# A change to a kernel

A Trainium2 kernel in raw Bass. Each change is traced through the code before it is run; then its result is given, and at the end why.

## The inputs

From the reference program:

~~~python
D_MODEL = 1024
BATCH = 1
SEQ = 1024
DEPTH = 2
DEC_BATCH = 1
DEC_SEQ = 32
PAST_LEN = 2048
CHUNK = 64
A_HEADS = 4
A_HEAD_DIM = 64
A_WIDTH = A_HEADS * A_HEAD_DIM
A_CHUNK = 128
B_HEADS = 8
B_KV_HEADS = 2
HEAD_DIM = 64
B_WIDTH = B_HEADS * HEAD_DIM
B_KV_WIDTH = B_KV_HEADS * HEAD_DIM
IDX_HEADS = 4
IDX_DIM = 64
TOPK_MAX = 256
Q_BLOCK = 128
ROPE_THETA = 10000.0
C_GROUPS = 4
C_WIDTH = 256
CONV_WIDTH = 31
MIX_WIDTH = A_WIDTH + B_WIDTH + C_WIDTH
D_FF = -(-(8 * D_MODEL) // (3 * 256)) * 256
N_MOD = 6
EPS = 1e-6
IN_SIZES = (2 * A_WIDTH, B_WIDTH, B_KV_WIDTH, B_KV_WIDTH, IDX_HEADS * IDX_DIM, IDX_DIM, IDX_HEADS, 2 * C_WIDTH)
N_IN = 2 * A_WIDTH + B_WIDTH + 2 * B_KV_WIDTH + IDX_HEADS * IDX_DIM + IDX_DIM + IDX_HEADS + 2 * C_WIDTH
kernel_name = 'hybrid_streaming_encoder_step'
_drawn_inputs = setup_inputs
def setup_inputs(seed: int = 0) -> dict:
    key = jax.random.key(seed)
    kk = jax.random.split(key, 26)
    nrm = lambda k, shape, s: jax.random.normal(k, shape, jnp.float32) * s
    return {
        'x_prompt': nrm(kk[0], (BATCH, SEQ, D_MODEL), 1.0),
        'x_sample': nrm(kk[1], (DEC_BATCH, DEC_SEQ, D_MODEL), 1.0),
        'cache_k': nrm(kk[2], (DEPTH, DEC_BATCH, PAST_LEN, B_KV_HEADS, HEAD_DIM), 1.0),
        'cache_v': nrm(kk[3], (DEPTH, DEC_BATCH, PAST_LEN, B_KV_HEADS, HEAD_DIM), 1.0),
        'cache_kidx': nrm(kk[4], (DEPTH, DEC_BATCH, PAST_LEN, IDX_DIM), 1.0),
        'state_conv': nrm(kk[5], (DEPTH, DEC_BATCH, CONV_WIDTH - 1, C_WIDTH), 0.5),
        'c_prompt': nrm(kk[6], (BATCH, D_MODEL), 1.0),
        'c_sample': nrm(kk[7], (DEC_BATCH, D_MODEL), 1.0),
        'w_ada': nrm(kk[8], (DEPTH, D_MODEL, N_MOD * D_MODEL), 0.5 * D_MODEL ** -0.5),
        'b_ada': nrm(kk[9], (DEPTH, N_MOD * D_MODEL), 0.01),
        'g_norm1': 1.0 + nrm(kk[10], (DEPTH, D_MODEL), 0.01),
        'g_norm2': 1.0 + nrm(kk[11], (DEPTH, D_MODEL), 0.01),
        'w_in': nrm(kk[12], (DEPTH, D_MODEL, N_IN), D_MODEL ** -0.5),
        'w_spatial': nrm(kk[13], (DEPTH, A_HEADS, A_CHUNK, A_CHUNK), A_CHUNK ** -0.5),
        'b_spatial': 1.0 + nrm(kk[14], (DEPTH, A_HEADS, A_CHUNK), 0.1),
        'w_dw': nrm(kk[15], (DEPTH, CONV_WIDTH, C_WIDTH), CONV_WIDTH ** -0.5),
        'b_dw': nrm(kk[16], (DEPTH, C_WIDTH), 0.01),
        'g_cnorm': 1.0 + nrm(kk[17], (DEPTH, C_WIDTH), 0.01),
        'w_out': nrm(kk[18], (DEPTH, MIX_WIDTH, D_MODEL), MIX_WIDTH ** -0.5),
        'w_gate': nrm(kk[19], (DEPTH, D_MODEL, D_FF), D_MODEL ** -0.5),
        'w_up': nrm(kk[20], (DEPTH, D_MODEL, D_FF), D_MODEL ** -0.5),
        'w_down': nrm(kk[21], (DEPTH, D_FF, D_MODEL), D_FF ** -0.5),
        'g_final': 1.0 + nrm(kk[22], (D_MODEL,), 0.01),
    }
def setup_inputs(seed=0):
    import zlib
    import numpy as np
    out = dict(_drawn_inputs(seed))
    spreads = {}
    factors = {'b_ada': 3.325,
     'g_norm1': 4.915,
     'g_norm2': 8.0,
     'b_spatial': 3.802,
     'b_dw': 8.0,
     'g_cnorm': 8.0,
     'g_final': 5.646}
    for name, (base, spread) in spreads.items():
        noise = np.random.default_rng([zlib.crc32(name.encode()), seed]).standard_normal(out[name].shape)
        drawn = base * np.exp(spread * noise) if base else spread * noise
        out[name] = __import__('jax').numpy.asarray(drawn.astype(out[name].dtype))
    for name, factor in factors.items():
        out[name] = (out[name] * factor).astype(out[name].dtype)
    return out
~~~

## The kernel

This version passes the check below. Parts that the changes do not touch are left out, as marked.

~~~python
from contextlib import ExitStack
import numpy as np
import concourse.bass as bass
from concourse import mybir
ALU = mybir.AluOpType
ACT = mybir.ActivationFunctionType
AX = mybir.AxisListType
F32 = mybir.dt.float32
F32R = mybir.dt.float32r
BF16 = mybir.dt.bfloat16
U32 = mybir.dt.uint32
P = 128
D = 1024
KD = D // P
SEQ, DEC, PAST = 1024, 32, 2048
TOK = SEQ + DEC
NT, TW = 3, TOK // 3
DEPTH = 2
# ... lines 19 to 49 left out
ORDER = [u for i in range(-1, QB) for u in
         [("L", n) for n, x in enumerate(L_UNITS) if x[0] == i + 1] + [("S", n) for n, x in enumerate(S_UNITS) if x[0] == i]]
PAIRS = (0, 4, 6)
PLACE = {u: PAIRS[at % 3] for at, u in enumerate(ORDER)}
IN_PLACE_BEFORE = {u: ORDER[at - 3] for at, u in enumerate(ORDER) if at >= 3}
# ... lines 55 to 71 left out
LN_EXP = "natural_log_exp_and_others"
# ... lines 73 to 77 left out
TILE = TOK * 4
ADA_PE, ADA_DVE = 3, 1
ADA_FIRST = 4 * (ADA_PE + ADA_DVE)
# ... lines 81 to 83 left out
    def __init__(self, sem, per_layer, first=0):
        self.sem, self.per_layer, self.first = sem, per_layer, first
    def at(self, l, n):
        assert not isinstance(n, int) or isinstance(l, int) or n + self.first > 0
        return l * self.per_layer + (n + self.first)
def build(nc, a, o):
    a, o = dict(a), dict(o)
    with ExitStack() as ctx:
        def signal(name, per_layer, first=0):
            return Signal(ctx.enter_context(nc.semaphore(name)), per_layer, first)
        base = nc.sbuf_base + (-nc.sbuf_base) % 64
        end = nc.sbuf_usable_end
        def place(name, off, shape, dt):
            size = int(np.prod(shape[1:])) * (2 if dt == BF16 else 4)
            assert base + off + size <= end, (name, base + off + size - end)
            return nc.alloc_sbuf_tensor_at(name, shape, dt, offset=base + off)
        X_O = 0
        H_O = X_O + KD * TILE
        RING_O = H_O + 2 * KD * TILE
        R_O = RING_O + 5 * 4096
        x = place("x", X_O, [P, KD, TOK], F32)
        h_hi = place("h_hi", H_O, [P, KD, TOK], F32R)
        h_lo = place("h_lo", H_O + KD * TILE, [P, KD, TOK], F32R)
        mix = place("mix", H_O, [P, KD, TOK], F32)
        W_O = H_O + KD * TILE
        vaug = place("vaug", W_O, [P, QB + 1, 2, P], F32)
        PT_O = W_O + (QB + 1) * 2 * P * 4
        vnat = place("vnat", PT_O, [P, QB + 1, P], F32)
        gv = place("gv", X_O, [P, 2, TOK], F32)
        gu = place("gu", X_O + 2 * TILE, [P, 2, TOK], F32)
        hp = place("hp", X_O + 4 * TILE, [P, 2, HPW], F32)
        cy = place("cy", X_O + 4 * TILE, [P, 2, TOK], F32)
        sg = place("sg", X_O + 4 * TILE + 2 * HPW * 4, [P, TOK], F32)
        wsp = place("wsp", X_O + 5 * TILE + 2 * HPW * 4, [P, 4, P], F32)
        assert X_O + 5 * TILE + 2 * HPW * 4 + 2048 <= H_O
# ... lines 119 to 125 stand in the diff
        hT = place("hT", R_O, [P, 2, HPB, CB], F32)
        CW_O = R_O + 2 * HPW * 4
# ... lines 128 to 134 stand in the diff
        SC_O = R_O + 9 * TILE
        score = place("score", SC_O, [P, SC_AT[-1]], F32)
# ... lines 137 to 142 stand in the diff
        st_tmp = place("st_tmp", Z_O + ZB, [P, TOK], F32)
        rank = place("rank", Z_O, [P, SEQ], F32)
        rank_samp = place("rank_samp", SC_O, [P, SAMPLE_KEYS], F32)
        CS_O = Z_O + 2 * ZB
        cossin = place("cossin", CS_O, [P, 2, TOK], F32)
        negmax = place("negmax", CS_O, [P, 8, P], F32R)
        recip = place("recip", CS_O + 4096, [64, 2, 512], F32)
        ada_later = [place(f"ada_later{s}", o, [P, D], F32)
                     for s, o in enumerate((X_O, X_O + 4096, X_O + 4 * TILE + 2 * HPW * 4))]
        ada_prod = [place(f"ada_prod{s}", X_O + 8192 + s * 4096, [P, D], F32) for s in range(2)]
        w_ada = [place(f"w_ada{s}", CS_O + s * 4096, [P, D], F32) for s in range(2)]
# ... lines 154 to 162 stand in the diff
        a_lo = place("a_lo", R_O + GROUPS[0] * TILE, [P, GROUPS[0], TOK], F32R)
        silu = place("silu", R_O + 2 * GROUPS[0] * TILE, [P, TOK], F32)
        act_f = place("act_f", R_O + (2 * GROUPS[0] + 1) * TILE, [P, TOK], F32)
        at = [CS_O + 2 * TILE]
        def small(name, shape, dt):
            t = place(name, at[0], shape, dt)
            at[0] += int(np.prod(shape[1:])) * (2 if dt == BF16 else 4)
            at[0] += -at[0] % 32
            return t
        vec = small("vec", [P, V_COLS], F32)
        con = small("con", [P, C_COLS], F32)
        q_samp = small("q_samp", [P, 4 * DEC], F32)
        qi_samp = small("qi_samp", [P, 2 * DEC], F32)
        ones_r = small("ones_r", [P, P], F32R)
        neg_ident = small("neg_ident", [P, 4, P], BF16)
        neg_fold = small("neg_fold", [DEC, 4, DEC], BF16)
        notsel_diag = small("notsel_diag", [P, P], BF16)
        fold = small("fold", [P, DEC], F32)
        wsel = small("wsel", [P, DEC], F32)
        wcol = small("wcol", [P, 1], F32)
        wi = small("wi", [P, QB + 1, 4], F32)
        cond_in = small("cond_in", [P, KD, 2], F32)
        cond = small("cond", [P, KD, 2], F32)
        mod_raw = small("mod_raw", [P, 2, 48], F32)
        mod = small("mod", [P, 6, KD, 2], F32)
        gain = small("gain", [P, 2, KD, 2], F32)
        eps = small("eps", [P, 1], F32)
        cond_row = small("cond_row", [P, 2, D], F32)
        smax2 = small("smax2", [P, 2, 2, 8], F32)
        smax_s = small("smax_s", [P, 2, N_SL + 1], F32)
        probs = [small(f"probs{s}", [P, 2, 512], F32) for s in range(2)]
# ... lines 194 to 203 left out
        ps = ctx.enter_context(nc.psum_tensor("ps", [P, 8, 512], F32))
# ... lines 205 to 207 left out
        def tiles3(bank):
            return ps[:, bank:bank + NT, 0:TW]
        def as3(ap):
# ... lines 211 to 217 left out
        DMA = 16
# ... lines 219 to 222 left out
        vec_loaded = signal("vec_loaded", DMA)
# ... lines 224 to 228 left out
        ada0_row = signal("ada0_row", 0)
        ada0_turned = signal("ada0_turned", 0)
# ... lines 231 to 236 left out
        ada_used = signal("ada_used", 48, 2)
# ... lines 238 to 240 left out
        sumsq_ready = signal("sumsq_ready", 2)
        rms_summed = signal("rms_summed", 2)
        rstd_ready = signal("rstd_ready", 2)
# ... lines 244 to 324 left out
        DOTS = [(n, i, c, min(512, (i + 1) * P - c), hp) for n, i in enumerate(SEARCHED)
# ... lines 326 to 328 left out
        def settle(eng):
            eng.sem_inc(carried.sem, 1)
# ... lines 331 to 333 left out
        def _(sp):
# ... lines 335 to 338 left out
            sp.dma_start(w_ada0[0][:], a["w_ada"][DEPTH - 1, 4 * ADA_PE:ADA_FIRST].rearrange("m p k -> p m k")).then_inc(ada0_loaded[0].sem, 16)
            for l in range(DEPTH):
# ... lines 341 to 344 left out
                def load_ada(m, slot):
                    sp.wait_ge(ada_used.sem, ada_used.at(l, m - 1))
# ... lines 347 to 350 left out
                if l:
                    sp.wait_ge(ada_used.sem, ada_used.at(l, 0))
                settle(sp)
                sp.dma_start(vec[:], a["vec"][l]).then_inc(vec_loaded.sem, 16)
# ... lines 355 to 411 left out
                if l == 0:
                    for m in range(ADA_FIRST, 48):
# ... lines 414 to 416 left out
                        sp.dma_start(ada_later[n % ADA_SLOTS][:], a["w_ada"][DEPTH - 1, m]).then_inc(later_loaded[n % ADA_SLOTS].sem, 16)
# ... lines 418 to 436 left out
                for g, nf in enumerate(GROUPS):
# ... lines 438 to 452 left out
            for i in range(KD):
                sp.wait_ge(h_hi_ready.sem, h_hi_ready.at(DEPTH, i + 1))
                sp.dma_start(o["y"][:, i], hf[i % 2][:]).then_inc(y_stored[i % 2].sem, 16)
            for s in range(2):
                sp.wait_ge(y_stored[s].sem, KD // 2 * 16)
            for done in (ki_stored, kv_stored, av_stored, conv_stored):
                sp.wait_ge(done.sem, done.at(DEPTH, 0))
        @block.gpsimd
        def _(pool):
            for l in range(DEPTH):
# ... lines 463 to 488 left out
                        nc.gpsimd.affine_select(out=wsp[:], in_=wsp[:], compare_op=ALU.is_ge, fill=0.0, base=0,
                                                pattern=[[0, 4], [1, P]], channel_multiplier=-1).then_inc(wsp_masked.sem, 1)
                    if j - 2 in (S_CG0, S_CG1):
                        m = (S_CG0, S_CG1).index(j - 2)
                        pool.wait_ge(z_act.sem, z_act.at(l, COPIED.index(j - 2) + 1))
                        for dst, t0, n in ((HP0, 0, SEQ), (HPS, SEQ, DEC)):
                            last = nc.gpsimd.tensor_tensor(hp[:, m, dst:dst + n], hp[:, m, dst:dst + n], sg[:, t0:t0 + n], ALU.mult)
                        last.then_inc(hp_ready.sem, 1)
                rotate(6)
                rotate(7)
                split_lo(FIRST_OUT, 0)
                pool.wait_ge(w_used.sem, w_used.at(l, IN_STRIPS))
                nc.gpsimd.memset(vaug[:, :, :, HD:P], 1.0).then_inc(vaug_ones.sem, 1)
                if l == 0:
                    for n in range(48 - ADA_FIRST):
                        m = ADA_FIRST + n
                        pool.wait_ge(later_loaded[n % ADA_SLOTS].sem, (n // ADA_SLOTS + 1) * 16)
                        w = ada_later[n % ADA_SLOTS]
                        if n >= 2:
                            pool.wait_ge(later_used.sem, n - 1)
                        for c, dst in enumerate((ada_prod[n % 2], w)):
                            last = nc.gpsimd.tensor_tensor(dst[:], w[:], cond_row[:, c, :], ALU.mult)
                        last.then_inc(later_times.sem, 1)
                split_lo(FIRST_OUT + 1, 1)
                with pool.Fori(0, (STRIPS - FIRST_OUT - 2) // 2) as n:
                    for e in range(2):
                        split_lo(n * 2 + (FIRST_OUT + 2 + e), e)
        @block.scalar
        def _(act):
            def power(dst, src, exponent, bias, scale, view=lambda v: v):
                nc.scalar.activation(view(dst), src, ACT.Ln, bias=bias, scale=scale)
                act.drain()
# ... lines 521 to 533 stand in the diff
                        if kk >= 2:
                            act.wait_ge(y_stored[kk % 2].sem, 16 * (kk // 2))
                        nc.scalar.mul(hf[kk % 2][:], xn[kk % 2][:], con[:, C_GF + kk:C_GF + kk + 1])\
                            .then_inc(h_hi_ready.sem, 1)
                        continue
                    if kk >= 2:
                        act.wait_ge(h_ready.sem, h_ready.at(l, c0 + kk - 1))
                    if kk == 0 and which == 0:
                        act.wait_ge(mod_ready.sem, mod_ready.at(l, 1))
                    for c, (t0, t1) in enumerate(((0, SEQ), (SEQ, TOK))):
                        nc.scalar.activation(hf[kk % 2][:, t0:t1], xn[kk % 2][:, t0:t1], ACT.Identity,
                                             bias=mod[:, 3 * which, kk, c:c + 1], scale=gain[:, which, kk, c:c + 1])
                    act.drain()
                    nc.scalar.copy(h_hi[:, kk, :], hf[kk % 2][:]).then_inc(h_hi_ready.sem, 1)
            def split_hi(l, j, slot):
                act.wait_ge(w_loaded.sem, w_loaded.at(l, (j + 1) * 16))
                if isinstance(j, int) and j == FIRST_OUT:
                    act.wait_ge(w_used.sem, w_used.at(l, j))
                else:
                    act.wait_ge(w_used.sem, w_used.at(l, j - 1))
                nc.scalar.copy(w_hi[slot][:], w_raw[:]).then_inc(w_hi_ready.sem, 1)
            def square_fed(l, kk, n, e):
                act.wait_ge(x_fed.sem, x_fed.at(l, n))
                act.wait_ge(sq_taken.sem, sq_taken.at(l, kk + (KD - 1)))
                square(kk, e)
            act.wait_ge(const_loaded.sem, 32)
            nc.scalar.activation(cond[:], cond_in[:], ACT.Silu).then_inc(cond_ready.sem, 1)
            def ada_row_out(n):
                act.wait_ge(ada0_pe.sem, n + 1)
                if n >= 2:
                    act.wait_ge(ada0_turned.sem, n - 1)
                nc.scalar.copy(ada_row[n % 2][:], ps[0:2, n % 2, :]).then_inc(ada0_row.sem, 1)
            for n in range(ADA_PE):
                act.dma_start(w_ada0[1 + n][:], a["w_ada0"][4 * n:4 * n + 4].rearrange("m p k -> p m k")).then_inc(ada0_loaded[1 + n].sem, 16)
            act.wait_ge(consts_made.sem, 1)
            act.wait_ge(x_loaded.sem, 16)
            for kk in range(KD):
                if kk >= 2:
                    act.wait_ge(sq_taken.sem, kk - 1)
                square(kk, kk % 2)
            act.wait_ge(row_loaded.sem, 16)
# ... lines 575 to 580 stand in the diff
                split_hi(l, 1, 1)
                n_dots = 0
                def relu_step(n, heads, w):
                    act.wait_ge(dots_ready.sem, dots_ready.at(l, n + 1))
                    if 2 <= n < N_DOTS + 2:
                        act.wait_ge(relu_taken.sem, relu_taken.at(l, n - 1))
                    nc.scalar.activation(relu[n % 2][:, 0:heads, 0:w], ps[:, 6:6 + heads, 0:w], ACT.Relu).then_inc(relu_ready.sem, 1)
                def count(step, scores):
                    act.wait_ge(cand_ready.sem, cand_ready.at(l, step + 1))
                    for n in scores:
                        rows = P if n < PSRCH else DEC
                        last = nc.scalar.activation(notsel[0:rows, SC_AT[n]:SC_AT[n + 1]],
                                                    score[0:rows, SC_AT[n]:SC_AT[n + 1]], ACT.Sign, scale=-1.0,
                                                    bias=s_cand[0:rows, n:n + 1].bitcast(F32),
                                                    accum_out=s_cnt[0:rows, n:n + 1])
                    last.then_inc(counted.sem, 1)
                def square_centred(s):
                    act.wait_ge(st_cent.sem, st_cent.at(l, s + 1))
                    if s:
                        act.wait_ge(st_done.sem, st_done.at(l, s))
                    for src, tmp, _ in stat_parts(s):
                        last = nc.scalar.activation(tmp, src, ACT.Square)
                    last.then_inc(st_sq.sem, 1)
                def deviation(s):
                    act.wait_ge(st_var.sem, st_var.at(l, s + 1))
                    for _, tmp, var in stat_parts(s):
                        nc.scalar.activation(tmp, var, ACT.Ln, bias=eps[:, 0:1], scale=1.0)
                    act.drain()
                    for _, tmp, _ in stat_parts(s):
                        last = nc.scalar.activation(tmp, tmp, ACT.Exp, scale=-0.5)
                    last.then_inc(st_rstd.sem, 1)
                searched = 0
                for j in range(IN_STRIPS):
                    bank = strip_bank(j)
                    if j == S_KIW:
                        act.wait_ge(w_used.sem, w_used.at(l, j + 1))
                        nc.scalar.copy(as3(wiT[64:68, :]), ps[64:68, bank:bank + NT, 0:TW]).then_inc(wi_rows.sem, 1)
                    if j in COPIED:
# ... lines 619 to 626 left out
                        elif j in (S_CG0, S_CG1):
                            if j == S_CG1:
                                act.wait_ge(hp_ready.sem, hp_ready.at(l, 1))
                            nc.scalar.activation(as3(sg[:]), tiles3(bank), ACT.Sigmoid).then_inc(z_act.sem, 1)
                        elif j == S_V:
                            nc.scalar.copy(as3(vT[:]), tiles3(bank)).then_inc(z_act.sem, 1)
                        else:
                            dst = {S_AV0: gv[:, 0, :], S_AV1: gv[:, 1, :], S_AU0: gu[:, 0, :], S_AU1: gu[:, 1, :]}[j]
                            nc.scalar.activation(as3(dst), tiles3(bank), ACT.Gelu).then_inc(z_act.sem, 1)
                    if j + 2 <= FIRST_OUT - 1:
                        split_hi(l, j + 2, j % 2)
                    if j == S_AU1:
                        nc.scalar.preload_act_table_set(LN_EXP)
# ... lines 640 to 680 left out
                for t, (i, kb) in enumerate(S_UNITS):
# ... lines 682 to 689 left out
                    if l == 0 and 0 <= t - ADA_FROM < 48 - ADA_FIRST:
                        n = t - ADA_FROM
                        act.wait_ge(later_times.sem, n + 1)
                        for c, src in enumerate((ada_prod[n % 2], ada_later[n % ADA_SLOTS])):
                            last = nc.scalar.activation(src[:], src[:], ACT.Copy, accum_out=mod_raw[:, c, ADA_FIRST + n:ADA_FIRST + n + 1])
# ... lines 695 to 698 left out
                for t, (c, w) in enumerate(SAMPLE_CHUNKS):
# ... lines 700 to 721 left out
                for g, nf in enumerate(GROUPS):
                    with act.Fori(0, nf) as f:
# ... lines 724 to 726 left out
                        nc.scalar.activation(as3(silu[:]), tiles3(0), ACT.Silu).then_inc(silu_ready.sem, 1)
# ... lines 728 to 740 left out
            act.wait_ge(x_fed.sem, x_fed.at(DEPTH, 0))
            norm(DEPTH, 0, final=True)
        @block.tensor
        def _(pe):
            def rms(l, which):
                pe.wait_ge(sumsq_ready.sem, sumsq_ready.at(l, which + 1))
                for t in range(NT):
                    last = nc.tensor.matmul(ps[:, 3 + t, 0:TW], ones, sumsq[:, t * TW:(t + 1) * TW],
                                            start=True, stop=True)
                last.then_inc(rms_summed.sem, 1)
            def strip(l, j, slot, bank, nk, hi, lo, k_ready=None, beside=None):
                pe.wait_ge(w_ready.sem, w_ready.at(l, j + 1))
                for kk in range(nk):
                    if k_ready is not None:
                        pe.wait_ge(k_ready[0].sem, k_ready[0].at(l, k_ready[1] + kk + 1))
                    for p, (wt, mv) in enumerate(((w_hi, hi), (w_hi, lo), (w_lo, hi))):
                        for t in range(NT):
                            last = nc.tensor.matmul(ps[:, bank + t, 0:TW], wt[slot][:, kk, :],
                                                    mv[:, kk, t * TW:(t + 1) * TW],
                                                    start=(kk == 0 and p == 0), stop=(kk == nk - 1 and p == 2))
                    if kk == nk - 1:
                        last.then_inc(w_used.sem, 1)
                    if beside is not None:
                        beside(kk)
            pe.wait_ge(const_loaded.sem, 32)
            pe.wait_ge(cond_ready.sem, 1)
            pe.wait_ge(consts_made.sem, 1)
            def turn_ada(n):
                pe.wait_ge(ada0_row.sem, n + 1)
                for e in range(4):
                    m = 4 * n + e
                    last = nc.tensor.matmul(ps[:, 7, 2 * m:2 * m + 2], ada_row[n % 2][:, e * P:(e + 1) * P], ident[0:2, 0:2],
                                            start=True, stop=True)
                last.then_inc(ada0_turned.sem, 1)
            for n in range(ADA_PE):
                pe.wait_ge(ada0_loaded[1 + n].sem, 16)
                if n >= 2:
                    pe.wait_ge(ada0_row.sem, n - 1)
                for kk in range(KD):
                    last = nc.tensor.matmul(ps[0:2, n % 2, :], cond[:, kk, :],
                                            w_ada0[1 + n][:, :, kk * P:(kk + 1) * P],
                                            start=(kk == 0), stop=(kk == KD - 1))
# ... lines 783 to 791 stand in the diff
                        pe.wait_ge(relu_ready.sem, relu_ready.at(l, n))
                    for e in range(2):
                        r = slice(64 * e, 64 * e + 64)
                        last = nc.tensor.matmul(ps[:, 6 + e, 0:w], qi[r, pr, i * P:(i + 1) * P], ki[r, c:c + w], start=True, stop=True)
                    last.then_inc(dots_ready.sem, 1)
                def sample_dots(c):
                    w = samp_chunks[c][1]
                    pe.wait_ge(relu_ready.sem, relu_ready.at(l, N_DOTS + c))
                    if c == 0:
                        pe.wait_ge(kic_loaded.sem, kic_loaded.at(l, 32))
                    settle(pe)
                    for e in range(2):
                        r = slice(64 * e, 64 * e + 64)
                        keys = kic[r, 512 * c:512 * c + 512] if c < 4 else ki[r, SEQ:TOK]
                        last = nc.tensor.matmul(ps[r, 6, 0:w], qi_samp[r, :], keys, start=True, stop=True)
                    last.then_inc(dots_ready.sem, 1)
                def sample_sum(c):
                    w = samp_chunks[c][1]
                    pe.wait_ge(relu_ready.sem, relu_ready.at(l, N_DOTS + c + 1))
                    if c >= 1:
                        pe.wait_ge(samp_taken.sem, samp_taken.at(l, c))
                    nc.tensor.matmul(ps[0:DEC, 7, 0:w], wsel[:], relu[(N_DOTS + c) % 2][:, 0, 0:w],
                                     start=True, stop=True).then_inc(samp_sum.sem, 1)
                def convolve(n):
                    m, group = n // 8, n // 2
                    pe.wait_ge(cw_loaded[n % CONV_SLOTS].sem, cw_loaded[n % CONV_SLOTS].at(l, (n // CONV_SLOTS + 1) * 16))
                    if n % 8 == 0:
                        pe.wait_ge(hp_turned.sem, hp_turned.at(l, m + 1))
                    if n == 0:
                        pe.wait_ge(samp_taken.sem, samp_taken.at(l, 5))
                    if n % 2 == 0 and group >= 2:
                        pe.wait_ge(conv_taken.sem, conv_taken.at(l, group - 1))
# ... lines 824 to 980 left out
                for c, (c0, w) in enumerate(SAMPLE_CHUNKS):
# ... lines 982 to 1025 left out
                        for n in range(2):
                            vals = vcache[:, c0 // P + kb, n, :] if c0 < PAST else vaug[0:DEC, QB, n, :]
                            last = nc.tensor.matmul(ps[:, 3 + n, 0:P], vals, probs[(N_S + t) % 2][0:rows, n, kb * P:(kb + 1) * P],
                                                    start=(c0 + kb == 0), stop=(c0 >= PAST))
                    last.then_inc(pv_used.sem, 1)
                for t in range(N_SS):
                    sst(t)
                    if t >= 1:
                        spv(t - 1)
                spv(N_SS - 1)
                pe.wait_ge(o_taken.sem, o_taken.at(l, QB + 1))
                for j in range(2):
                    strip(l, FIRST_OUT + j, j, 3 * j, KD, m_hi, m_lo, (m_ready, 0) if j == 0 else None)
                with pe.Fori(1, KD // 2) as d:
                    for e in range(2):
                        pe.wait_ge(x_mixed.sem, x_mixed.at(l, d * 2 + (e - 1)))
                        strip(l, d * 2 + (FIRST_OUT + e), e, 3 * e, KD, m_hi, m_lo)
                rms(l, 1)
                for g, nf in enumerate(GROUPS):
                    with pe.Fori(0, nf) as f:
                        for e, taken in enumerate((silu_ready, act_ready)):
                            pe.wait_ge(x_fed.sem, x_fed.at(l, KD * g))
                            pe.wait_ge(taken.sem, taken.at(l, f + G_BLOCK[g]))
                            strip(l, f * 2 + (G_STRIP[g] + e), e, 3 * e, KD, h_hi, h_lo,
                                  (h_ready, KD) if (g, e) == (0, 0) else None)
                    with pe.Fori(0, KD // 2) as d:
                        for e in range(2):
                            pe.wait_ge(x_fed.sem, x_fed.at(l, d * 2 + (KD * g + e - 1)))
                            strip(l, d * 2 + (G_STRIP[g] + 2 * nf + e), e, 3 * e, nf, a_hi, a_lo,
                                  (a_ready, G_BLOCK[g]) if e == 0 else None)
            rms(DEPTH, 0)
        @block.vector
# ... lines 1058 to 1071 stand in the diff
                        nc.vector.tensor_tensor(xn[kk % 2][:], x[:, kk, :], rstd[:], ALU.mult).then_inc(xn_ready.sem, 1)
                    if kk >= 1 and not final:
                        dve.wait_ge(h_hi_ready.sem, h_hi_ready.at(l, c0 + kk))
                        nc.vector.tensor_tensor(h_lo[:, kk - 1, :], hf[(kk - 1) % 2][:], h_hi[:, kk - 1, :].bitcast(F32),
                                                ALU.subtract).then_inc(h_ready.sem, 1)
            def add_square(value, e):
                dve.wait_ge(sq_ready.sem, value)
                nc.vector.tensor_tensor(sumsq[:], sumsq[:], sq[e][:], ALU.add).then_inc(sq_taken.sem, 1)
                dve.drain()
            def modulate(w, m):
                for c in range(2):
                    last = nc.vector.scalar_tensor_tensor(out=junk[:] if c == 0 else w, in0=w, scalar=1.0,
                                                          in1=cond_row[:, c, :], op0=ALU.mult, op1=ALU.mult,
                                                          accum_out=mod_raw[:, c, bass.ds(m, 1)])
                return last
            def next_layer(l, f, c):
                slot = c % 2
                dve.wait_ge(ada_loaded[slot].sem, ada_loaded[slot].at(l, (f + (c // 2 + 1)) * 16))
                modulate(w_ada[slot][:], f * 2 + c).then_inc(ada_used.sem, 1)
                dve.drain()
            def modulation(l, which, s0, s1):
                b_ada = vec[:, V_BADA + KD * s0:V_BADA + KD * s1].rearrange("p (s k) -> p s k", k=KD)
                for c in range(2):
                    nc.vector.tensor_tensor(mod[:, s0:s1, :, c], mod_raw[:, c, KD * s0:KD * s1].rearrange("p (s k) -> p s k", k=KD),
                                            b_ada, ALU.add)
                dve.drain()
                g0 = (V_G1, V_G2)[which]
                for c in range(2):
                    last = nc.vector.scalar_tensor_tensor(out=gain[:, which, :, c], in0=mod[:, 3 * which + 1, :, c],
                                                          scalar=1.0, in1=vec[:, g0:g0 + KD], op0=ALU.add, op1=ALU.mult)
                last.then_inc(mod_ready.sem, 1)
            dve.wait_ge(const_loaded.sem, 32)
            nc.vector.memset(eps[:], EPS)
            nc.vector.memset(score[:], 0.0)
            nc.vector.memset(s_cnt[:], 0.0)
            nc.vector.memset(w_raw[:], 0.0)
            nc.vector.tensor_copy(ones_r[:], ones)
            for b in range(4):
                nc.vector.tensor_scalar(neg_ident[:, b, :], ident, -BIG, None, ALU.mult)
                nc.vector.tensor_scalar(neg_fold[:, b, :], ident[0:DEC, 0:DEC], -BIG, None, ALU.mult)
                nc.vector.tensor_copy(fold[DEC * b:DEC * (b + 1), :], ident[DEC * b:DEC * (b + 1), DEC * b:DEC * (b + 1)])
            nc.vector.tensor_copy(notsel_diag[:], con[:, C_NSD:C_NSD + P])
            dve.drain()
            dve.sem_inc(consts_made.sem, 1)
            for passed in (x_fed, w_ready, w_used, w_used, silu_ready, act_ready):
                dve.sem_inc(passed.sem, 1)
            dve.wait_ge(x_loaded.sem, 16)
            nc.vector.memset(sumsq[:], 0.0)
# ... lines 1120 to 1134 stand in the diff
                norm(l, 0)
                def rotate(bank, rows, dst, before):
                    z = ps[0:rows, bank:bank + NT, 0:TW]
                    nc.vector.tensor_tensor(as3(dst), z, as3(cos[0:rows, :]), ALU.mult)
                    if before is not None:
                        dve.wait_ge(before[0].sem, before[0].at(l, before[1]))
                    nc.vector.stream_shuffle(as3(swapped[0:rows, :]), z, swap_pairs).then_inc(z_rot.sem, 1)
                def count(out_col, n, scalar, compare):
                    rows = P if n < NSRCH - 1 else DEC
                    nc.vector.tensor_scalar(notsel[0:rows, SC_AT[n]:SC_AT[n + 1]], score[0:rows, SC_AT[n]:SC_AT[n + 1]],
                                            scalar, None, compare, ALU.add, accum_out=out_col[0:rows, n:n + 1])
                def start_search(n0, n1):
                    for n in range(n0, n1):
                        count(s_cnt, n, 0.0, ALU.is_ge)
                    dve.drain()
                    nc.vector.tensor_scalar(s_tmp[:, n0:n1], s_cnt[:, n0:n1], float(TOPK), None, ALU.is_ge)
                    dve.drain()
                    nc.vector.tensor_scalar(s_sgn[:, n0:n1], s_tmp[:, n0:n1], 2.0, -1.0, ALU.mult, ALU.add)
                    for need, c in ((s_rank, C_WK), (s_need, C_WK + 2 * NSRCH)):
                        nc.vector.tensor_tensor(need[:, n0:n1], s_tmp[:, n0:n1], con[:, c + n0:c + n1], ALU.mult)
                    dve.drain()
                    for need, c in ((s_rank, C_WK + NSRCH), (s_need, C_WK + 3 * NSRCH)):
                        nc.vector.tensor_tensor(need[:, n0:n1], need[:, n0:n1], con[:, c + n0:c + n1], ALU.add)
                    nc.vector.memset(s_thr[:, n0:n1], 0)
                    nc.vector.memset(s_bit[:], 1 << 30)
                    turn(n0, n1)
                    dve.drain()
                def turn(n0, n1):
                    for n in range(n0, n1):
                        rows = P if n < NSRCH - 1 else DEC
                        sc = score[0:rows, SC_AT[n]:SC_AT[n + 1]]
                        nc.vector.tensor_scalar(sc, sc, s_sgn[0:rows, n:n + 1], None, ALU.mult)
# ... lines 1167 to 1258 left out
                for j in range(IN_STRIPS):
# ... lines 1260 to 1271 left out
                    if j == S_QI1:
# ... lines 1273 to 1278 left out
                        for r, h in enumerate((0, 2, 1, 3)):
# ... lines 1280 to 1298 left out
                    if j == 6:
                        for sn, i in enumerate(SEARCHED):
# ... lines 1301 to 1304 left out
                    if j + 1 == SAMPLE_IN:
                        for c, (c0, w) in enumerate(samp_chunks):
# ... lines 1307 to 1346 left out
                def maxima(i, searched):
                    smax = smax2[:, i % 2]
                    units = [s for s, u in enumerate(L_UNITS) if u[0] == i]
                    beat = len(units) // 4
                    for at, s in enumerate(units):
# ... lines 1352 to 1409 left out
                for c, (c0, w) in enumerate(SAMPLE_CHUNKS):
# ... lines 1411 to 1419 left out
                if l == 0:
                    dve.wait_ge(later_used.sem, 48 - ADA_FIRST)
                    modulation(l, 1, 2, 6)
# ... lines 1423 to 1426 left out
                def add_gated(which, d, bank, done):
                    for c, dst, src in (
# ... lines 1429 to 1431 left out
                        last = nc.vector.scalar_tensor_tensor(out=dst, in0=src, scalar=mod[:, which, d, c:c + 1],
# ... lines 1433 to 1445 left out
                for g, nf in enumerate(GROUPS):
                    with dve.Fori(0, nf) as f:
                        dve.wait_ge(w_used.sem, w_used.at(l, f * 2 + (G_STRIP[g] + 2)))
                        dve.wait_ge(silu_ready.sem, silu_ready.at(l, f + (G_BLOCK[g] + 1)))
                        nc.vector.tensor_tensor(as3(act_f[:]), as3(silu[:]), tiles3(3), ALU.mult).then_inc(act_ready.sem, 1)
# ... lines 1451 to 1466 left out
            norm(DEPTH, 0, final=True)
# ... lines 1468 to 1470 left out
def _rotary():
    half = HD // 2
    inv = np.power(np.float64(10000.0), (np.float32(-2.0) * np.arange(half, dtype=np.float32) / np.float32(HD))
# ... lines 1474 to 1479 left out
def kernel(**inputs):
# ... lines 1481 to 1491 left out
    w_in = np.zeros((DEPTH, IN_STRIPS, P, KD, P), np.float32)
    for j, c in enumerate(cols):
        w_in[:, j, :, :, 0:len(c)] = A["w_in"][:, :, c].reshape(DEPTH, KD, P, len(c)).transpose(0, 2, 1, 3)
    rows = np.concatenate([np.arange(256)] + [256 + h * HD + np.arange(HD) for b in range(4) for h in (b, 4 + b)]
                          + [768 + np.arange(256)])
    def strips(w, kb):
        return w.reshape(DEPTH, kb, P, -1, P).transpose(0, 3, 2, 1, 4)
    def by_part(v):
        return v.reshape(DEPTH, -1, P).transpose(0, 2, 1)
    bs = A["b_spatial"].reshape(DEPTH, 2, 2, 1, P)
    bs = np.broadcast_to(bs, (DEPTH, 2, 2, HD, P)).reshape(DEPTH, 2, P, P).transpose(0, 2, 1, 3).reshape(DEPTH, P, 2 * P)
    bdw = np.repeat(A["b_dw"].reshape(DEPTH, 2, 4, CB).transpose(0, 2, 1, 3).reshape(DEPTH, 4, 2 * CB), CB, 1)
# ... lines 1504 to 1508 left out
    taps = taps.reshape(2, 4, 8, 4, DEPTH, 2, CB, CB)
    convw = np.zeros((DEPTH, 2, 8, 4, CB, 4, 2, 4, CB), np.float32)
    for b in range(4):
        convw[:, :, :, b, :, :, :, b, :] = taps[:, b].transpose(3, 0, 1, 5, 2, 4, 6)
    convw = convw.reshape(DEPTH, CONV_LOADS, P, 8, P)
# ... lines 1514 to 1519 left out
    for n, w in enumerate(WIDTHS):
# ... lines 1521 to 1526 left out
    arrays = {
# ... lines 1528 to 1533 left out
        "w_ada": np.roll(A["w_ada"].transpose(0, 2, 1).reshape(DEPTH, 48, P, D), -1, 0),
        "w_ada0": strips(A["w_ada"], KD)[0, 0:4 * ADA_PE].reshape(4 * ADA_PE, P, D),
        "cond_row": np.broadcast_to(np.stack([A["c_prompt"][0], A["c_sample"][0]])[None], (P, 2, D)),
# ... lines 1537 to 1542 left out
        "kcache": ck.transpose(0, 2, 3, 1).reshape(DEPTH, P, PAST),
        "vcache": A["cache_v"][:, 0].reshape(DEPTH, PAST // P, P, 2, HD).transpose(0, 2, 1, 3, 4),
        "state": A["state_conv"][:, 0].reshape(DEPTH, CW - 1, 2, P).transpose(0, 3, 2, 1),
    }
    arrays = {f"in_{n}": np.ascontiguousarray(v) for n, v in arrays.items()}
    shapes = {"ki": (DEPTH, HD, TOK), "k": (DEPTH, P, TOK), "v": (DEPTH, P, TOK), "av": (DEPTH, P, 2, DEC),
              "cp": (DEPTH, P, 2, CW - 1), "cs": (DEPTH, P, 2, CW - 1), "y": (P, KD, TOK)}
# ... lines 1550 to 1556 left out
    y = got["y"].transpose(2, 1, 0).reshape(TOK, D)
    back = np.argsort(pair)
    kk = got["k"].reshape(DEPTH, 2, HD, TOK)[:, :, back].transpose(0, 3, 1, 2)
    vv = got["v"].reshape(DEPTH, 2, HD, TOK).transpose(0, 3, 1, 2)
    ki = got["ki"][:, back].transpose(0, 2, 1)
    cp, cs = (got[n].transpose(0, 3, 2, 1).reshape(DEPTH, 1, CW - 1, 256) for n in ("cp", "cs"))
    av = got["av"].transpose(0, 3, 2, 1).reshape(DEPTH, 1, DEC, 256)
# ... lines 1564 to 1566 left out
~~~

## The check

Each version is built for the chip and then run in the instruction-level simulator with its race detector on. The run must end, and the outputs must be finite and agree with the reference within bounds. A version can fail by a data race, a semaphore race, a deadlock, NaN or inf, wrong values, a read of memory that it has not written, or a refusal by the build. The simulator fills memory that was never written with NaN and refuses most reads of bytes that still belong to an earlier tile.

## Change 1, to the kernel above

~~~diff
--- before.py
+++ after.py
@@ -119,7 +119,7 @@
         w_raw = place("w_raw", RING_O, [P, KD, P], F32)
         w_hi = [place(f"w_hi{s}", RING_O + 4096 * (1 + s), [P, KD, P], F32R) for s in range(2)]
         w_lo = [place(f"w_lo{s}", RING_O + 4096 * (3 + s), [P, KD, P], F32R) for s in range(2)]
-        w_ada0 = [place(f"w_ada0_{s}", o, [P, 4, D], F32) for s, o in enumerate((H_O, H_O + 16384, R_O, R_O + 16384))]
+        w_ada0 = [place(f"w_ada0_{s}", o, [P, 4, D], F32) for s, o in enumerate((H_O, H_O + 16384, H_O + 32768, R_O))]
         q = place("q", R_O, [P, 4, TOK], F32)
         k = place("k", R_O + 4 * TILE, [P, TOK], F32)
         vT = place("vT", R_O + 5 * TILE, [P, TOK], F32)
@@ -128,7 +128,6 @@
         cw = [place(f"cw{s}", CW_O + s * 4096, [P, 8, P], F32) for s in range(CONV_SLOTS)]
         kic = place("kic", CW_O + 8192, [P, PAST], F32)
         assert CW_O + CONV_SLOTS * 4096 <= R_O + 6 * TILE
-        ada_row = [place(f"ada_row{s}", R_O + 8 * TILE + s * 2048, [2, 4 * P], F32) for s in range(2)]
         qi = place("qi", R_O + 6 * TILE, [P, 2, TOK], F32)
         ki = place("ki", R_O + 8 * TILE, [P, TOK], F32)
         notsel = place("notsel", R_O + 6 * TILE, [P, SC_AT[-1]], BF16)
@@ -137,6 +136,7 @@
         kcache = place("kcache", SC_O, [P, PAST], F32)
         vcache = place("vcache", SC_O + PAST * 4, [P, PAST // P, 2, P], F32)
         Z_O = SC_O + SC_AT[-1] * 4
+        ada_row = [place(f"ada_row{s}", Z_O + s * 2048, [2, 4 * P], F32) for s in range(2)]
         swapped = place("swapped", Z_O, [P, TOK], F32)
         wiT = place("wiT", Z_O + ZB, [P, TOK], F32)
         co = place("co", Z_O + ZB, [P, SEQ // CB + 1, CB], F32)
@@ -154,9 +154,9 @@
         junk = place("junk", Z_O - 4 * D, [P, D], F32)
         sq = [place(f"sq{s}", H_O + (KD + 5 + s) * TILE, [P, TOK], F32) for s in range(2)]
         sumsq = place("sumsq", H_O + (KD + 7) * TILE, [P, TOK], F32)
-        rstd = place("rstd", R_O + 3 * TILE, [P, TOK], F32)
-        xn = [place(f"xn{s}", R_O + (4 + s) * TILE, [P, TOK], F32) for s in range(2)]
-        hf = [place(f"hf{s}", R_O + (6 + s) * TILE, [P, TOK], F32) for s in range(2)]
+        rstd = place("rstd", R_O + 4 * TILE, [P, TOK], F32)
+        xn = [place(f"xn{s}", R_O + (5 + s) * TILE, [P, TOK], F32) for s in range(2)]
+        hf = [place(f"hf{s}", R_O + (7 + s) * TILE, [P, TOK], F32) for s in range(2)]
         m_hi = place("m_hi", R_O, [P, KD, TOK], F32R)
         m_lo = place("m_lo", R_O + KD * TILE, [P, KD, TOK], F32R)
         a_hi = place("a_hi", R_O, [P, GROUPS[0], TOK], F32R)
@@ -521,13 +521,16 @@
                 return nc.scalar.activation(dst, dst, ACT.Exp, scale=exponent)
             def square(kk, e):
                 nc.scalar.activation(sq[e][:], x[:, kk, :], ACT.Square).then_inc(sq_ready.sem, 1)
+            def find_rstd(l, which):
+                nc.scalar.preload_act_table_set(LN_EXP)
+                act.wait_ge(rms_summed.sem, rms_summed.at(l, which + 1))
+                power(rstd[:], tiles3(3), -0.5, eps[:, 0:1], 1.0 / D, as3).then_inc(rstd_ready.sem, 1)
             def norm(l, which, final=False):
                 c0 = KD * which
                 if which == 0 and not final:
                     split_hi(l, 0, 0)
-                nc.scalar.preload_act_table_set(LN_EXP)
-                act.wait_ge(rms_summed.sem, rms_summed.at(l, which + 1))
-                power(rstd[:], tiles3(3), -0.5, eps[:, 0:1], 1.0 / D, as3).then_inc(rstd_ready.sem, 1)
+                if (l, which) != (0, 0):
+                    find_rstd(l, which)
                 for kk in range(KD):
                     act.wait_ge(xn_ready.sem, xn_ready.at(l, c0 + kk + 1))
                     if final:
@@ -575,6 +578,8 @@
             nc.scalar.activation(cond_row[:], cond_row[:], ACT.Silu).then_inc(row_ready.sem, 1)
             for n in range(ADA_PE):
                 ada_row_out(n)
+                if n == 1:
+                    find_rstd(0, 0)
             for l in range(DEPTH):
                 act.wait_ge(x_fed.sem, x_fed.at(l, 0))
                 norm(l, 0)
@@ -783,9 +788,12 @@
                 last.then_inc(ada0_pe.sem, 1)
                 if n >= 1:
                     turn_ada(n - 1)
+                if n == 1:
+                    rms(0, 0)
             turn_ada(ADA_PE - 1)
             for l in range(DEPTH):
-                rms(l, 0)
+                if l:
+                    rms(l, 0)
                 def dots(n):
                     _, i, c, w, pr = DOTS[n]
                     if n >= 1:
@@ -1058,14 +1066,21 @@
         def _(dve):
             def norm(l, which, final=False):
                 c0 = KD * which
-                dve.sem_inc(sumsq_ready.sem, 1)
-                if which == 0 and not final:
+                if (l, which) != (0, 0):
+                    dve.sem_inc(sumsq_ready.sem, 1)
+                if which == 0 and 0 < l < DEPTH:
                     dve.wait_ge(vec_loaded.sem, vec_loaded.at(l, 16))
                     modulation(l, 0, 0, 2)
-                    if l:
-                        modulation(l, 1, 2, 6)
+                    modulation(l, 1, 2, 6)
                 dve.wait_ge(rstd_ready.sem, rstd_ready.at(l, which + 1))
                 for kk in range(KD + 1):
+                    if (l, which, kk) == (0, 0, 1):
+                        dve.wait_ge(ada0_turned.sem, ADA_PE)
+                        nc.vector.tensor_copy(mod_raw[:, :, 0:4 * ADA_PE],
+                                              ps[:, 7, 0:8 * ADA_PE].rearrange("p (m c) -> p c m", c=2)).then_inc(ada_used.sem, 2)
+                        dve.drain()
+                        dve.wait_ge(vec_loaded.sem, vec_loaded.at(l, 16))
+                        modulation(l, 0, 0, 2)
                     if kk < KD:
                         if kk >= 2:
                             dve.wait_ge(h_hi_ready.sem, h_hi_ready.at(l, c0 + kk - 1))
@@ -1120,15 +1135,12 @@
             dve.drain()
             for kk in range(KD):
                 add_square(kk + 1, kk % 2)
+            dve.sem_inc(sumsq_ready.sem, 1)
             dve.wait_ge(row_ready.sem, 1)
             dve.wait_ge(ada0_loaded[0].sem, 16)
             for e in range(4):
                 modulate(w_ada0[0][:, e], 4 * ADA_PE + e)
                 dve.drain()
-            dve.wait_ge(ada0_turned.sem, ADA_PE)
-            nc.vector.tensor_copy(mod_raw[:, :, 0:4 * ADA_PE],
-                                  ps[:, 7, 0:8 * ADA_PE].rearrange("p (m c) -> p c m", c=2)).then_inc(ada_used.sem, 2)
-            dve.drain()
             cos = cossin[:, 0, :]
             swap_pairs = [i ^ 1 for i in range(32)]
             for l in range(DEPTH):
~~~

### Trace

**Step 1. Hunks.**
- Hunk 1: `w_ada0` offsets become H_O, H_O+16384, H_O+32768, R_O.
- Hunks 2 and 3: `ada_row` moves from R_O+8·TILE to Z_O.
- Hunk 4: `rstd` moves to R_O+4·TILE, `xn` to tiles 5 and 6, `hf` to tiles 7 and 8.
- Hunk 5: ScalarE's rstd code becomes `find_rstd`, skipped inside `norm(0, 0)`.
- Hunk 6: `find_rstd(0, 0)` runs after `ada_row_out(1)`.
- Hunk 7: PE runs `rms(0, 0)` inside the ada loop at n=1 (banks 3 to 5), and `rms(l, 0)` only for l=1 at the loop head.
- Hunk 8: in VectorE's `norm`, `sumsq_ready`, the `ada0_turned` wait, the bank 7 copy, `ada_used` +2 and `modulation(0, 0, 0, 2)` move to kk=1.
- Hunk 9: VectorE increments `sumsq_ready` right after the squares; the copy is removed there.

**Step 2. Start-up bytes.** TILE = 1056·4 = 4224. The new `w_ada0[2]` spans H_O+32768 to H_O+49152. `sq[0]` starts at H_O+13·4224 = H_O+54912 and `sumsq` at H_O+63360, so the squares running meanwhile are clear of it. `w_ada0[3]` spans R_O to R_O+16384; `rstd` starts at R_O+16896, `xn[0]` at 21120, and `hf[1]` ends at R_O+9·TILE, which is SC_O. Early writes of `rstd` and `xn[0]` therefore miss a slice that is still loading or being read. The old rstd at R_O+12672 would have hit it.

**Step 3. `ada_row` at Z_O.** It takes 4096 bytes from Z_O. `junk` ends exactly at Z_O, `score[:]` also ends at Z_O, and `swapped` covers the same bytes. VectorE's memset of `score` and writes of `junk` do not reach it. Can `swapped` be written while PE still reads `ada_row`? VectorE executes `dve.wait_ge(ada0_turned.sem, ADA_PE)` in `norm(0, 0)` before any `rotate`, and `ada0_turned`=3 comes from the last turning matmul. `cossin` starts at Z_O+2·ZB, beyond `swapped`.

**Step 4. Cycle check across engines.** ScalarE: squares, `row_ready`, `ada_row_out(0)` waits `ada0_pe`≥1, `ada_row_out(1)` waits ≥2, then `find_rstd` waits `rms_summed`≥1, then `ada_row_out(2)` waits `ada0_pe`≥3 and `ada0_turned`≥1.
PE: n=0 gives `ada0_pe`=1. n=1 gives 2, and `turn_ada(0)` waits `ada0_row`≥1, supplied. `rms(0, 0)` waits `sumsq_ready.at(0, 1)`=1. n=2 waits `ada0_row`≥1, gives `ada0_pe`=3, `turn_ada(1)` waits 2, and the final `turn_ada(2)` waits 3.
VectorE raises `sumsq_ready` after eight `add_square` calls, which need only ScalarE's squares, issued before every ada row. The increment no longer sits behind `row_ready` or `ada0_loaded[0]`. The chain has no cycle.

**Step 5. Visibility of `sumsq`.** `add_square` ends in `dve.drain()`, and the `sem_inc` follows the eighth drain. The PSUM page asks for a drain before a standalone increment; it is there.

**Step 6. PSUM banks.** `rms` writes banks 3 to 5 on PE. ScalarE reads them through `tiles3(3)` while PE goes on with bank 0 (n=2) and bank 7 (turns). These banks are disjoint. Bank 0 is reused at n=2 after `ada0_row`≥1, which says row 0 was read. Bank 7 is read by VectorE after `ada0_turned`≥3, when no turn is left. Could a later PE write to bank 7 overtake that read? The dots read `qi` and `ki`, which VectorE makes after this copy in its own order. The first input strip's feed depends on `h_ready`; its exact call is left out, but h_lo[0] is written after the copy as well.

**Step 7. VectorE `norm(0, 0)` by hand.** It waits `rstd_ready`≥1, then kk=0 writes `xn[0]` and raises `xn_ready` to 1. At kk=1 it waits `ada0_turned`≥3, copies mod_raw columns 0 to 11, drains, waits `vec_loaded`≥16, and calls `modulation` on columns 0 to 15. Columns 12 to 15 came from `modulate` with a drain each. `mod_ready` reaches 1. Then come `xn[1]`, the wait `h_hi_ready`≥1, and h_lo[0]. ScalarE at kk=0 waits `xn_ready`≥1 and `mod_ready`≥1, and both arrive before VectorE waits on it. At kk=8 only h_lo[7] is done. The trips in the middle are as before.
Does ScalarE reach the norm? It still needs the `x_fed` bias increment, given at start, and weight strip 0, whose wait is unchanged.

**Step 8. h writes over `w_ada0`.** h_hi[0..7] covers `w_ada0[0]`, `w_ada0[1]` and the first 1024 bytes of `w_ada0[2]`; h_lo[0..3] covers the rest. ScalarE writes h_hi only after `mod_ready`≥1, which follows VectorE's modulates and `ada0_turned`=3. The TensorE page states that matmuls complete in program order, so all ada matmuls have finished reading by then. VectorE writes h_lo[0] after the same wait. h_lo[7] over `sumsq` follows `rms_summed` through `rstd_ready`.

**Step 9. `ada_used`.** The initial +2 now comes at kk=1. `load_ada` in layer 0 waits `at(0, m-1)`=m+1, so it may start later but not earlier. Its call sites are left out. The `vec` load for l=0 is preceded by no printed `ada_used` wait, since `if l:` guards it, so VectorE's wait for `vec` does not depend on its own later increment. Later totals are the same: 2+48=50 = `at(1, 0)`.

**Step 10. The other norms with moved buffers.** In `norm(l, 1)`, `hf[1]` at tile 8 now lies on m_lo[0] and on the `ki` bytes. PE's `rms(l, 1)` stands behind every output strip, and ScalarE writes only after `rms_summed`, so m_lo has been read. The `ki` store must already precede the m_lo write over those bytes; that wait is among the lines left out and is untouched. In the FFN, tile 8 may be a_lo or silu depending on `GROUPS`, which is not printed. The first strip carries `(h_ready, KD)` and waits for all eight h_lo, the last readers of `hf`, so anything derived from a finished strip comes afterwards. In layer 1 and the final norm, `rms` follows all a strips. `vT`, `k`, `qi` and `ki` in layer l follow the input strips likewise.

**Step 11. Branches.** `0 < l < DEPTH` at which=0 selects l=1 only, with both modulations as before; the final norm (l=2) takes none. `sumsq_ready` totals: (0,0) once outside, the others once each inside `norm`. `rms_summed` and `rstd_ready` are raised once per norm. In `find_rstd(0, 0)`, `eps` is covered by `consts_made`, and LN_EXP is preloaded after the last Silu. The copies and Identity that follow are filler functions, present in every set as the ScalarE page says.

**Step 12. Weighing.** No fault was found. The riskiest new access is the early `rstd`/`xn[0]` write beside the live `w_ada0[3]`, closed by `R_O + 4 * TILE` = 16896 against 16384. Next is the h_hi/h_lo write over `w_ada0[2]`, closed by `dve.wait_ge(ada0_turned.sem, ADA_PE)` before `mod_ready`. The remaining doubt lies in unprinted waits. The forecast is a pass.

Verdict before the run: it passes the check (chance of passing: 91 in 100).

### Result

The version passed the check. It also gave the right result on a Trainium2 chip.

## Why change 1 passed

A near version failed with a data race:

~~~text
RaceCondition: Single-core race (core 0)
WRITE(rstd_107) without proper synchronization with prior op READ(w_ada0_3_69) which is PE instruction #24, but this WRITE is only synchronized with PE instructions through #23.
Prior Instruction I-3910 :  PE Matmult wait:S[ada0_row]>=1 out=[dt.float32@ps_set:[[4096, 2], [1, 512]]] in=[dt.float32@w_ada0_3_69_set:[[4096, 128], [1024, 4], [1, 128]], dt.float32@cond_131_set:[[16, 128], [1, 2]]] start_tensor_calc=True stop_tensor_calc=False tile_size=(128, 32) tile_position=(0, 0) 
[cut]
~~~

From that version to this one:

~~~diff
--- before.py
+++ after.py
@@ -120,5 +120,5 @@
         w_hi = [place(f"w_hi{s}", RING_O + 4096 * (1 + s), [P, KD, P], F32R) for s in range(2)]
         w_lo = [place(f"w_lo{s}", RING_O + 4096 * (3 + s), [P, KD, P], F32R) for s in range(2)]
-        w_ada0 = [place(f"w_ada0_{s}", o, [P, 4, D], F32) for s, o in enumerate((H_O, H_O + 16384, R_O, R_O + 16384))]
+        w_ada0 = [place(f"w_ada0_{s}", o, [P, 4, D], F32) for s, o in enumerate((H_O, H_O + 16384, H_O + 32768, R_O))]
         q = place("q", R_O, [P, 4, TOK], F32)
         k = place("k", R_O + 4 * TILE, [P, TOK], F32)
@@ -129,5 +129,4 @@
         kic = place("kic", CW_O + 8192, [P, PAST], F32)
         assert CW_O + CONV_SLOTS * 4096 <= R_O + 6 * TILE
-        ada_row = [place(f"ada_row{s}", R_O + 8 * TILE + s * 2048, [2, 4 * P], F32) for s in range(2)]
         qi = place("qi", R_O + 6 * TILE, [P, 2, TOK], F32)
         ki = place("ki", R_O + 8 * TILE, [P, TOK], F32)
@@ -138,4 +137,5 @@
         vcache = place("vcache", SC_O + PAST * 4, [P, PAST // P, 2, P], F32)
         Z_O = SC_O + SC_AT[-1] * 4
+        ada_row = [place(f"ada_row{s}", Z_O + s * 2048, [2, 4 * P], F32) for s in range(2)]
         swapped = place("swapped", Z_O, [P, TOK], F32)
         wiT = place("wiT", Z_O + ZB, [P, TOK], F32)
@@ -155,7 +155,7 @@
         sq = [place(f"sq{s}", H_O + (KD + 5 + s) * TILE, [P, TOK], F32) for s in range(2)]
         sumsq = place("sumsq", H_O + (KD + 7) * TILE, [P, TOK], F32)
-        rstd = place("rstd", R_O + 3 * TILE, [P, TOK], F32)
-        xn = [place(f"xn{s}", R_O + (4 + s) * TILE, [P, TOK], F32) for s in range(2)]
-        hf = [place(f"hf{s}", R_O + (6 + s) * TILE, [P, TOK], F32) for s in range(2)]
+        rstd = place("rstd", R_O + 4 * TILE, [P, TOK], F32)
+        xn = [place(f"xn{s}", R_O + (5 + s) * TILE, [P, TOK], F32) for s in range(2)]
+        hf = [place(f"hf{s}", R_O + (7 + s) * TILE, [P, TOK], F32) for s in range(2)]
         m_hi = place("m_hi", R_O, [P, KD, TOK], F32R)
         m_lo = place("m_lo", R_O + KD * TILE, [P, KD, TOK], F32R)
~~~

The early rstd is the weak point. PE issues `rms(0, 0)` at `n == 1` and then reads `w_ada0[3]` for n=2. ScalarE's `find_rstd(0, 0)` waits only for `rms_summed`, so nothing orders its write after those reads.

The near version shows this. There `w_ada0[3]` lay at R_O+16384 to R_O+32768 and `rstd` at R_O+12672 to R_O+16896, which is 512 bytes shared. Counting PE matmuls gives 8+8 for n=0 and 1, 4 turns and 3 rms matmuls, or 23. The message says the write is synchronized "only" through #23 and names #24, the first n=2 matmul, which waits for `ada0_row` at 1.

In this version no order is needed. `w_ada0[3]` ends at R_O+16384 and `rstd` starts at R_O+16896. The third slice moved to H_O+32768 to H_O+49152, below `sq[0]` at H_O+54912. The h writes over it come after `dve.wait_ge(ada0_turned.sem, ADA_PE)`, directly for h_lo and through `mod_ready` for h_hi.

The rule, from the code and the message, is that a wait covers PE work only up to the instruction that increments. In the kernel before the change, `rms(0, 0)` followed every ada matmul, so its increment covered them.

The trace in hindsight. Step 2 decided it: it set `rstd` at 16896 against a slice ending at 16384 and said the old rstd would have hit the slice. The near run shows the old rstd hitting that slice at its earlier place, R_O+16384. Step 8 closed the writes over `w_ada0[2]`.

Step 1 is wrong to list `sumsq_ready` among the things that hunk 8 moves to kk=1: hunk 8 only skips it in `norm(0, 0)`, and hunk 9 raises it right after the squares, as steps 4, 5 and 11 use it. One wording in step 11, "LN_EXP is preloaded after the last Silu", holds for start-up only: the FFN runs `ACT.Silu` again in every layer. The recounted offsets and semaphore values in the other steps stand.

Steps 6, 9 and 10 rested on left-out lines: the first strip's feed, the `load_ada` call sites, the `ki` store's wait and `GROUPS`. The pass settles these for the simulator, and the chip gave the right result in its own run.

To carry over. When a producer's matmuls are moved ahead of other matmuls on PE, compare in bytes every buffer written behind that producer's semaphore with the operands of the matmuls that now follow it, since the semaphore does not cover them.
